# A change to a kernel

A Trainium2 kernel in Tile. Each change is traced through the code before it is run; then its result is given, and at the end why.

## The inputs

From the reference program:

~~~python
D_MODEL = 1024
BATCH = 1
SEQ = 2048
DEPTH = 1
DEC_BATCH = 1
DEC_SEQ = 64
PAST_LEN = 1024
CHUNK = 64
D_POOL = D_MODEL // 2
N_POOL_GROUPS = 4
POOL_GROUP = D_POOL // N_POOL_GROUPS
POOL_WINDOWS = (2, 4, 8, 16)
POOL_BUF = max(POOL_WINDOWS) - 1
D_LSTM = D_MODEL - D_POOL
N_HEADS = 4
HEAD_DIM = D_LSTM // N_HEADS
D_MIX = D_POOL + D_LSTM
D_IN = D_POOL + 4 * D_LSTM + 2 * N_HEADS
D_FF = 2816
CONV_W = 3
CONV_BUF = CONV_W - 1
EPS = 1e-6
kernel_name = 'hymba_pool_mlstm_convffn_stream'
_drawn_inputs = setup_inputs
def setup_inputs(seed: int = 0) -> dict:
    key = jax.random.key(seed)
    ks = jax.random.split(key, 32)
    f32 = jnp.float32
    nrm = lambda k, s, sc: jax.random.normal(k, s, f32) * sc
    b_i = nrm(ks[0], (DEPTH, N_HEADS), 0.1)
    b_f = jnp.linspace(3.0, 6.0, N_HEADS, dtype=f32)[None, :] + nrm(ks[1], (DEPTH, N_HEADS), 0.1)
    return {
        'x_prompt': nrm(ks[2], (BATCH, SEQ, D_MODEL), 1.0),
        'x_sample': nrm(ks[3], (DEC_BATCH, DEC_SEQ, D_MODEL), 1.0),
        'state_pool': nrm(ks[4], (DEPTH, DEC_BATCH, POOL_BUF, D_POOL), 1.0),
        'state_mlstm_C': nrm(ks[5], (DEPTH, DEC_BATCH, N_HEADS, HEAD_DIM, HEAD_DIM), 0.1),
        'state_mlstm_n': nrm(ks[6], (DEPTH, DEC_BATCH, N_HEADS, HEAD_DIM), 0.1),
        'state_mlstm_m': jax.random.uniform(ks[7], (DEPTH, DEC_BATCH, N_HEADS), f32, 0.0, 1.0),
        'state_conv': nrm(ks[8], (DEPTH, DEC_BATCH, CONV_BUF, 2 * D_FF), 1.0),
        'c_prompt': nrm(ks[9], (BATCH, D_MODEL), 1.0),
        'c_sample': nrm(ks[10], (DEC_BATCH, D_MODEL), 1.0),
        'w_ada': nrm(ks[11], (DEPTH, D_MODEL, 6 * D_MODEL), 0.5 * D_MODEL ** -0.5),
        'b_ada': nrm(ks[12], (DEPTH, 6 * D_MODEL), 0.01),
        'g_norm1': 1.0 + nrm(ks[13], (DEPTH, D_MODEL), 0.05),
        'w_in': nrm(ks[14], (DEPTH, D_MODEL, D_IN), D_MODEL ** -0.5),
        'b_gate': jnp.concatenate([b_i, b_f], -1),
        'w_pool': nrm(ks[15], (DEPTH, N_POOL_GROUPS, POOL_GROUP, POOL_GROUP), POOL_GROUP ** -0.5),
        's_pool': 1.0 + nrm(ks[16], (DEPTH, D_POOL), 0.05),
        'g_head': 1.0 + nrm(ks[17], (DEPTH, D_LSTM), 0.05),
        'w_out': nrm(ks[18], (DEPTH, D_MIX, D_MODEL), D_MIX ** -0.5),
        'g_norm2': 1.0 + nrm(ks[19], (DEPTH, D_MODEL), 0.05),
        'w_up': nrm(ks[20], (DEPTH, D_MODEL, 2 * D_FF), D_MODEL ** -0.5),
        'w_conv': nrm(ks[21], (DEPTH, CONV_W, 2 * D_FF), CONV_W ** -0.5),
        'b_conv': nrm(ks[22], (DEPTH, 2 * D_FF), 0.01),
        'w_down': nrm(ks[23], (DEPTH, D_FF, D_MODEL), D_FF ** -0.5),
        'g_final': 1.0 + nrm(ks[24], (D_MODEL,), 0.05),
    }
def setup_inputs(seed=0):
    import zlib
    import numpy as np
    out = dict(_drawn_inputs(seed))
    spreads = {}
    factors = {'state_pool': 3.271,
     'state_mlstm_m': 7.52,
     's_pool': 5.561,
     'g_head': 8.0,
     'b_conv': 34.177,
     'state_conv': 4.354}
    for name, (base, spread) in spreads.items():
        noise = np.random.default_rng([zlib.crc32(name.encode()), seed]).standard_normal(out[name].shape)
        drawn = base * np.exp(spread * noise) if base else spread * noise
        out[name] = __import__('jax').numpy.asarray(drawn.astype(out[name].dtype))
    for name, factor in factors.items():
        out[name] = (out[name] * factor).astype(out[name].dtype)
    return out
~~~

## The kernel

This version passes the check below. Parts that the changes do not touch are left out, as marked.

~~~python
from contextlib import ExitStack
import numpy as np
import concourse.bass as bass
import concourse.tile as tile
from concourse import mybir
from concourse._compat import with_exitstack
F32 = mybir.dt.float32
F32R = mybir.dt.float32r
AF = mybir.ActivationFunctionType
ALU = mybir.AluOpType
PSUM = bass.MemoryType.PSUM
DRAM = bass.MemoryType.DRAM
# ... lines 13 to 50 left out
def tile_layer(ctx: ExitStack, tc: tile.TileContext, xT, vecs, cst, rst, w_mod, w_ada, c_rows, w_qkou, w_v, w_pool,
# ... lines 52 to 54 left out
    cp = ctx.enter_context(tc.tile_pool(name="cp", bufs=1))
    wp = ctx.enter_context(tc.tile_pool(name="wp", bufs=WB))
    large, small, third = [ctx.enter_context(tc.tile_pool(name=nm, bufs=b, space=PSUM))
                           for nm, b in (("pl", 4), ("ps", 2), ("pt", 2))]
    turn = {"mm": [large] * 4, "m2": [small, small, third, third]}
    def bank(nm, shape=(P, 512)):
        q = turn[nm]
        q.append(q.pop(0))
        return q[-1].tile(list(shape), F32, tag="bank", name=nm)
    dr = ctx.enter_context(tc.tile_pool(name="dr", bufs=1, space=DRAM))
# ... lines 65 to 68 left out
    rctx, actx = ExitStack(), ExitStack()
    fctx = ctx.enter_context(ExitStack())
    sp = rctx.enter_context(tc.tile_pool(name="sp", bufs=5, side="right"))
    gap = rctx.enter_context(tc.tile_pool(name="gap", bufs=1, side="right"))
    gap = gap.tile([P, 56], F32, tag="gap", name="gap")
    mx = rctx.enter_context(tc.tile_pool(name="mx", bufs=KD, side="right"))
    hp = actx.enter_context(tc.tile_pool(name="hp", bufs=KD))
    sm = actx.enter_context(tc.tile_pool(name="sm", bufs=2))
# ... lines 77 to 99 left out
    live = [0]
# ... lines 101 to 103 left out
    x0, c0 = [[t[:, i * GT:(i + 1) * GT] for t in [big(mx.tile([P, 2, TMAX], F32R, tag="mx", name=f"mx{k}"))
                                                  for k in range(4)] for i in range(2)] for _ in range(2)]
# ... lines 106 to 130 left out
        return wp.tile([P, WN], F32, tag="raw", name="raw", bufs=RB)
# ... lines 132 to 182 left out
    for g in range(NG):
# ... lines 184 to 188 left out
        o.segs = [(0, GT, 0)] + ([(GT, TMAX, 1)] if o.last else [])
# ... lines 190 to 192 left out
        for bi, (lo, hi) in enumerate(o.blks):
            for (a, b, s) in o.segs:
# ... lines 195 to 249 left out
        held = None
# ... lines 251 to 287 left out
        u.at = pos[0]
# ... lines 289 to 368 left out
            if at == 4 and not quiet and not spare:
                tick(3)
            if spare and at in (1, 3, 4, 6):
                tick(1)
        for i in (1, 3):
            tick(i)
        for gen in list(bg[2]):
            if next(gen, 0) == 0:
                bg[2].remove(gen)
    def hl_tile(k):
        return hp.tile([P, 2, TMAX], F32R, tag="hl", name=f"hl{k}")
    def mx_tile(k):
        return mx.tile([P, 2, TMAX], F32R, tag="mx", name=f"mx{k}")
    def split(dst, src, w):
        act.activation(dst[:, 0, :w], src, AF.Copy)
        dve.tensor_tensor(out=dst[:, 1, :w], in0=src, in1=dst[:, 0, :w].bitcast(F32), op=ALU.subtract)
    def sq_acc(ssum, src, T, first):
        if first:
            act.activation(ssum[:, :T], src, AF.Square)
        else:
            s = scr()
            act.activation(s[:, :T], src, AF.Square)
            dve.tensor_tensor(out=ssum[:, :T], in0=ssum[:, :T], in1=s[:, :T], op=ALU.add)
    def ssum_tile():
        return sp.tile([P, TMAX], F32, tag="ssum", name="ssum", bufs=1)
    def rstd_cols(sums, o, out):
        ps = m2_ps()
        for ti, (lo, n, s) in enumerate(o.chunks):
            for i, t in enumerate(sums):
                pe.matmul(ps[:n, ti:ti + 1], t[:, lo:lo + n], ones[:, 0:1], start=(i == 0), stop=(i == len(sums) - 1))
        for (a, b, n, s) in o.tsegs:
            dve.tensor_scalar(out=out[:n, a:b], in0=ps[:n, a:b], scalar1=1.0 / D, scalar2=EPS,
                              op0=ALU.mult, op1=ALU.add)
            pool.tensor_tensor(out=out[:n, a:b], in0=out[:n, a:b], in1=half[:n, :b - a], op=ALU.pow)
    def rstd_rows(ssum, o, out, done):
        pt, R = m2_ps(), scr()
        for ti, (lo, n, s) in enumerate(o.chunks):
            c, d = ti % 4 * 32, ti // 4 * P
            pe.matmul(pt[c:c + 32, d:d + n], ones[:, 0:32], ssum[:, lo:lo + n], start=True, stop=True)
        dve.tensor_copy(R[:, :P], pt[:, :P])
        if o.last:
            dve.tensor_copy(R[:32, P:P + TS], pt[:32, P:P + TS])
        yield
        pt = m2_ps()
        pe.transpose(pt[:, :P], R[:, :P], ident)
        if o.last:
            pe.transpose(pt[:TS, P:P + 32], R[:32, P:P + TS], ident[:32, :32])
        pv = pt.rearrange("p (c t) -> p c t", t=32)
        for (a, b, n, s) in o.tsegs:
            dve.tensor_scalar(out=out[:n, a:b], in0=pv[:n, a:b, 0], scalar1=1.0 / D, scalar2=EPS,
                              op0=ALU.mult, op1=ALU.add)
            pool.tensor_tensor(out=out[:n, a:b], in0=out[:n, a:b], in1=half[:n, :b - a], op=ALU.pow)
        done.append(1)
    def bcast(rs, o, box):
        rb = sp.tile([P, TMAX], F32, tag="rb", name="rb", bufs=1)
        dg = scr()
        dh = sp.tile([P, TMAX], F32R, tag="scr", name="dh")
        dl = sp.tile([P, TMAX], F32R, tag="scr", name="dl")
        for (a, b, n, s) in o.tsegs:
            lo = a * P
            w = (b - a) * n
            v = dg[:n, lo:lo + w].rearrange("p (t c) -> p t c", c=n)
            dve.tensor_tensor(out=v, in0=ident[:n, :n].unsqueeze(1).broadcast_to([n, b - a, n]),
                              in1=rs[:n, a:b].unsqueeze(2).broadcast_to([n, b - a, n]), op=ALU.mult)
            act.activation(dh[:n, lo:lo + w], dg[:n, lo:lo + w], AF.Copy)
            dve.tensor_tensor(out=dl[:n, lo:lo + w], in0=dg[:n, lo:lo + w], in1=dh[:n, lo:lo + w].bitcast(F32),
                              op=ALU.subtract)
        yield
        yield
        for (a, b, n, s) in o.tsegs:
            lo = a * P
            w = (b - a) * n
            ps = m2_ps()
            pe.matmul(ps[:, :w], ones_r[:n, :], dh[:n, lo:lo + w], start=True, stop=False)
            pe.matmul(ps[:, :w], ones_r[:n, :], dl[:n, lo:lo + w], start=False, stop=True)
            act.activation(rb[:, lo:lo + w], ps[:, :w], AF.Copy)
        box.append(rb)
        yield
    def modulate(dst, x, k, rb, G, sh, o):
        t = scr()
        for (a, b, s) in o.segs:
            dve.scalar_tensor_tensor(out=t[:, a:b], in0=x[:, a:b], scalar=G[:, k, s:s + 1], in1=rb[:, a:b],
                                     op0=ALU.mult, op1=ALU.mult)
            act.activation(dst[:, 0, a:b], t[:, a:b], AF.Identity, bias=sh(k, s))
            dve.scalar_tensor_tensor(out=dst[:, 1, a:b], in0=t[:, a:b], scalar=sh(k, s),
                                     in1=dst[:, 0, a:b].bitcast(F32), op0=ALU.add, op1=ALU.subtract)
    x2d = dr.tile([KD, P, NTOK], F32, tag="x2d", name="x2d")
    h2d = dr.tile([KD, P, FT], F32, tag="h2d", name="h2d")
    Bd = dr.tile([len(BN), 4, P, 2, FH], F32, tag="Bd", name="Bd")
    RS2 = cp.tile([P, NCH], F32, tag="RS2", name="RS2")
    pool.memset(RS2, 0.0)
    RF = cp.tile([P, 6], F32, tag="RF", name="RF")
    pool.memset(RF, 0.0)
    def load_x(k, o):
        x = scr()
        nc.sync.dma_start(out=x[:, :o.T], in_=xT[k, :, o.t0:o.t0 + o.T])
        return x
    def norm_apply(o, box, h):
        xs = [big(hl_tile(k)) for k in range(KD)]
        for k, x in enumerate(xs):
            nc.sync.dma_start(out=x[:, :o.T], in_=xT[k, :, o.t0:o.t0 + o.T])
        yield
        for k, x in enumerate(xs):
            d = hl_tile(k)
            modulate(d, x, k, box[0], G1, sh1, o)
            h.append(d)
            if k != 3:
                yield
    def stat2(o, ssum):
        out = RS2[:, 4 * o.g:4 * o.g + len(o.chunks)]
        for _ in range(12):
            yield
        rstd_cols([ssum], o, out)
        yield
    def outproj(o, mix, between):
        order = [4, 5, 6, 7, 3, 2, 1, 0]
        ssum = None if o.last else ssum_tile()
        now = Urgent(nc.vector)
        nx = [load_x(n, o) for n in (0, 1)]
        for rows in [(0, 1)] + [(n,) for n in range(2, KD)]:
            xs = nx
            Ws = [Row() for _ in rows]
            pss = [[mm_ps() for _ in o.blks] for _ in rows]
            if len(rows) == 1:
                gemm(pss[0], Ws[0], mix, o, order=order, ups=(4,))
            else:
                for W, ps in zip(Ws, pss):
                    gemm(ps, W, mix, o, ks=order[:6], order=order)
                quiet.clear()
                for W, ps in zip(Ws, pss):
                    gemm(ps, W, mix, o, ks=order[6:], order=order, late=1)
            nx = [load_x(rows[-1] + 1, o)] if rows[-1] + 1 < KD else []
            for n, x, ps in zip(rows, xs, pss):
                for (bi, pa, pb, a, b, s) in o.pieces:
                    now.scalar_tensor_tensor(out=x[:, a:b], in0=ps[bi][:, pa:pb], scalar=gt1(n, s), in1=x[:, a:b],
                                             op0=ALU.mult, op1=ALU.add)
                nc.sync.dma_start(out=x2d[n, :, o.t0:o.t0 + o.T], in_=x[:, :o.T])
            if rows[0] == 0:
                between()
                if o.last:
                    ssum = fscr("ssum")
            for n, x in zip(rows, xs):
                sq_acc(ssum, x[:, :o.T], o.T, n == 0)
        if o.last:
            bg[0].append(stat2(o, ssum))
        else:
            side.append(rstd_rows(ssum, o, RS2[:, 4 * o.g:4 * o.g + len(o.chunks)], []))
    fgroups = []
    for g in range(NFG):
        o = Grp()
        o.g, o.t0, o.T = g, g * FT, FT
        o.last = g == NFG - 1
        o.segs = [(0, TP - o.t0, 0), (TP - o.t0, FT, 1)] if o.last else [(0, FT, 0)]
        o.pieces = [(i, max(a, i * FH) - i * FH, min(b, i * FH + FH) - i * FH, max(a, i * FH), min(b, i * FH + FH), s)
                    for i in range(2) for (a, b, s) in o.segs if max(a, i * FH) < min(b, i * FH + FH)]
        fgroups.append(o)
    B = []
    def fscr(dt=F32):
        if dt in ("rb", "ssum"):
            return spare[0].tile([P, FT], F32, tag=dt, name=dt)
        return spare[0].tile([P, FT], dt, tag="fscr", name="fscr", bufs=4)
    spare = []
    class Sums:
        def __init__(self):
            self.tiles = {}
        def make(self, nm, j):
# ... lines 535 to 619 left out
        after = dict(B11=[(b11, b12, b11)], B22=[(b12, b22, b12), (b22, b22, b11)], T1=[(b21, b21, b22)])
# ... lines 621 to 670 left out
    if True:
        a1 = actx.enter_context(tc.tile_pool(name="a1", bufs=1))
        a2 = actx.enter_context(tc.tile_pool(name="a2", bufs=2))
# ... lines 674 to 850 left out
            pr = third.tile([P, 512], F32, tag="bank", name="pr")
# ... lines 852 to 863 left out
            p2 = [third.tile([P, 512], F32, tag="bank", name="p2") for _ in range(2)]
# ... lines 865 to 903 left out
        ET = mybir.EngineType
        WPT = a1.tile([P, 512], F32, tag="WPT", name="WPT")
        junk.append(a1.tile([P, 512], F32, tag="junk", name="junk"))
# ... lines 907 to 964 left out
        def gate_rows(o, gt, cols):
# ... lines 966 to 997 left out
            for (a, b, s) in o.segs:
# ... lines 999 to 1066 left out
        def lstm(o, hd, qko, va, cols, mix):
# ... lines 1068 to 1071 left out
            at = a2.tile([P, TMAX], F32, tag="at", name="at")
# ... lines 1073 to 1145 left out
            sf = sm.tile([P, 5], F32, tag="sf", name="sf")
            for (a, b, n, s) in o.tsegs:
                den = nd[:n, a:b, 128]
                dve.tensor_tensor(out=sf[:n, a:b], in0=den, in1=den, op=ALU.mult)
                dve.tensor_tensor(out=sf[:n, a:b], in0=sf[:n, a:b], in1=CL[:n, a:b, 2, hd], op=ALU.max)
                dve.scalar_tensor_tensor(out=sf[:n, a:b], in0=sf[:n, a:b], scalar=EPS, in1=sq[:n, a:b],
                                         op0=ALU.mult, op1=ALU.add)
                pool.tensor_tensor(out=sf[:n, a:b], in0=sf[:n, a:b], in1=half[:n, :b - a], op=ALU.pow)
                hs = nd[:n, a:b, 0:128]
                dve.tensor_tensor(out=hs, in0=hs, in1=sf[:n, a:b].unsqueeze(2).broadcast_to([n, b - a, P]),
                                  op=ALU.mult)
            def end():
                hp = scr()
                for (a, b, n, s) in o.tsegs:
                    lo, w = a * P, (b - a) * n
                    ph = m2_ps() if o.last else mm_ps()
                    for ti in range(a, b):
                        c0 = (ti - a) * n
                        pe.transpose(ph[:, c0:c0 + n], nd[:n, ti, 0:128], ident[:n, :n])
                    act.activation(hp[:, lo:lo + w], ph[:, :w], AF.Copy, scale=GH[:, hd:hd + 1])
                dve.scalar_tensor_tensor(out=hp[:, :T], in0=th[:, :T], scalar=1.0, in1=hp[:, :T],
                                         op0=ALU.add, op1=ALU.mult)
                split(mix, hp[:, :T], T)
            if hd < NH - 1:
                ends.append(end)
            else:
                for _ in range(5 - len(o.segs)):
                    yield
                end()
            yield
        def poolmix(o, gi, ps, mix):
            act, dve = Urgent(nc.scalar), Urgent(nc.vector)
            w = 2 << gi
            u = a1.tile([P, UE], F32, tag="u", name="u")
            s1 = a1.tile([P, UE], F32, tag="s1", name="s1")
            s2 = a1.tile([P, UE], F32, tag="s2", name="s2")
            E = UE if o.last else 16 + GT
            pool.tensor_copy(u[:, 0:16], UH[:, 0, gi, :])
            uo = (16, GT + 32)
            for (bi, pa, pb, a, b, s) in o.pieces:
                d0 = uo[s] + a - (GT if s else 0)
                act.activation(u[:, d0:d0 + b - a], ps[bi][:, pa:pb], AF.Copy)
            if o.last:
                pool.tensor_copy(u[:, 16 + GT:32 + GT], UH[:, 1, gi, :])
                pool.tensor_copy(PO[:, 0, gi, :], u[:, GT + 1:GT + 16])
                pool.tensor_copy(PO[:, 1, gi, :], u[:, UE - 15:UE])
            else:
                pool.tensor_copy(UH[:, 0, gi, :], u[:, GT:GT + 16])
            cur, sh, st = u, 1, 1
            bufs = [s1, s2]
            for i in range(gi + 1):
                nx = bufs[i % 2]
                dve.tensor_tensor(out=nx[:, st:E], in0=cur[:, st:E], in1=cur[:, st - sh:E - sh], op=ALU.add)
                cur = nx
                sh *= 2
                st += sh
            yield
            df = scr()
            for (a, b, s) in o.segs:
                d0 = uo[s]
                n = b - a
                if o.g == 0:
                    dve.tensor_tensor(out=df[:, 0:16], in0=cur[:, 16:32],
                                      in1=C[:, C_CNT + 16 * gi:C_CNT + 16 * gi + 16], op=ALU.mult)
                    dve.tensor_tensor(out=df[:, 0:16], in0=df[:, 0:16], in1=u[:, 16:32], op=ALU.subtract)
                    a, d0, n = 16, 32, n - 16
                dve.scalar_tensor_tensor(out=df[:, a:b], in0=cur[:, d0:d0 + n], scalar=1.0 / w, in1=u[:, d0:d0 + n],
                                         op0=ALU.mult, op1=ALU.subtract)
            split(mix, df[:, :o.T], o.T)
            yield
        def nothing():
            pass
        def leave():
            drain(1, 2, 3, 4)
            nc.sync.dma_start(out=o_pool, in_=PO)
            nc.sync.dma_start(out=o_C[:, 0], in_=SP[0])
            nc.sync.dma_start(out=o_C[:, 1], in_=SN)
            nc.sync.dma_start(out=o_m[0], in_=M[:, GT:GT + 1])
            nc.sync.dma_start(out=o_m[1], in_=M[:, TMAX + 1:TMAX + 2])
            actx.close()
# ... lines 1226 to 1231 stand in the diff
                bg[4].append(weight_sums())
            if o.g > 0:
                bg[3].append(ada(2 + o.g))
            if o.g == 0:
                with tc.manual_schedule(engines={ET.PE, ET.Activation, ET.DVE, ET.Pool}):
                    ps_v = first()
                    dve.tensor_copy(M[:, GT + 1:GT + 2], RV[:, 2:3])
                    dve.tensor_scalar(out=GH, in0=V[:, V_GH:V_GH + NH], scalar1=0.5, scalar2=None, op0=ALU.mult)
# ... lines 1240 to 1245 stand in the diff
            if o.g == 0:
                t = scr()
                nc.sync.dma_start(out=t[:P, :NH], in_=cst[:P, NCST + 512:NCST + 512 + NH])
                dve.tensor_copy(E_r, t[:P, :NH])
            if o.g == 0:
                bg[3].append(ada(2, quarter))
            if o.last:
                xs = [t[:, j * FH:(j + 1) * FH] for t in [big(mx_tile(k)) for k in range(4)] for j in range(3)]
            elif o.g:
                xs = rows_of(groups[o.g + 1])
            mix = [None] * NH + [mx_tile(NH + hd) for hd in range(NH)]
            box, hn = [], []
            q1 = None
            for hd in range(NH):
                qko = proj_qko(o, h, q1)
                q1 = proj_q(o, h) if o.g == 0 and hd == 0 else None
                if o.g == 0 and hd == 0:
                    xs = rows_of(groups[1])
                    t = scr()
                    tc.keep_in_program_order(nc.sync.dma_start(out=t[:, :512], in_=w_pool.rearrange("p g c -> p (g c)")))
                    for gi in range(4):
                        act.activation(WPT[:, gi * P:(gi + 1) * P], t[:, gi * P:(gi + 1) * P], AF.Copy,
                                       scale=V[:, V_SP + gi:V_SP + gi + 1])
                    side.append(fold())
                if o.g == 1 and hd == 0:
                    nc.sync.dma_start(out=SS, in_=st_C)
                    nc.sync.dma_start(out=UH[:, 1], in_=st_pool)
                if hd == 0:
                    drain(0)
                bg[0].append(lstm(o, hd, qko, va, cols, mix[4 + hd]))
                if hd == 0:
                    if o.last:
                        bg[1].append(norm_h(fgroups[0], xs, lambda dt: sp.tile([P, TMAX], dt, tag="scr", name="scr")))
                    else:
                        bg[1].append(norm1(groups[o.g + 1], xs, box))
            drain(3)
            while side:
                extra()
            quiet.append(1)
            mix[:NH] = [mx_tile(gi) for gi in range(NH)]
            for gi in U_ORDER:
                ps = proj(o, h)
                pg = poolmix(o, gi, ps, mix[gi])
                next(pg)
                bg[2].append(pg)
            drain(1)
            if o.last:
                outproj(o, mix, leave)
            else:
                bg[1].append(norm_apply(groups[o.g + 1], box, hn))
# ... lines 1296 to 1301 stand in the diff
    turn.update(mm=[third] * 2 + [large] * 4, m2=[small] * 2)
    PT = TP - fgroups[-1].t0
    EX = 2 + PT + 2 + TS
    UC = f1.tile([P, 2 * NF, 2], F32, tag="UC", name="UC")
    pool.memset(UC, 0.0)
    OC = f2.tile([P, 2, 2 * NF, 2], F32, tag="OC", name="OC")
    ahead[:] = [7, 4, WB, 1]
    live[0] = sum(u.w is not None for u in pend)
    todo = []
    def do(n=1):
        for _ in range(n):
            if todo:
                todo.pop(0)()
    def both_of(a, b):
        return lambda: (a(), b())
    def ext_tile(o, f, tag):
        ext = f1.tile([P, EX], F32, tag="e" + tag, name="e" + tag, bufs=EB)
        pool.tensor_copy(ext[:, 0:2], UC[:, f, :])
        if o.last:
            pool.tensor_copy(ext[:, PT + 2:PT + 4], V[:, V_SC + 2 * f:V_SC + 2 * f + 2])
        return ext
    def wc(j, f):
        return V[:, V_WC + 44 * j + f:V_WC + 44 * j + f + 1]
    def conv_scale(o, f, ext, tag):
        if o.last:
            pool.tensor_copy(OC[:, 0, f, :], ext[:, PT:PT + 2])
            pool.tensor_copy(OC[:, 1, f, :], ext[:, EX - 2:EX])
        else:
            pool.tensor_copy(UC[:, f, :], ext[:, FT:FT + 2])
        E = EX - 2 if o.last else FT
        t = f1.tile([P, EX], F32, tag="t", name="t" + tag, bufs=3)
        act.activation(t[:, :E], ext[:, 2:2 + E], AF.Identity, scale=wc(2, f), bias=V[:, V_BC + f:V_BC + f + 1])
        return t
    def conv_tap(o, f, ext, t, j):
        E = EX - 2 if o.last else FT
        dve.scalar_tensor_tensor(out=t[:, :E], in0=ext[:, j:j + E], scalar=wc(j, f), in1=t[:, :E],
                                 op0=ALU.mult, op1=ALU.add)
    def spans(o, half):
        return [(pa, pb, a + 2 + 2 * s) for (i, pa, pb, a, b, s) in o.pieces if i == half]
    later = []
    def behind():
        while later:
            later.pop(0)()
    def product(bk, Bo, nm, first):
        pump()
        settle()
        U = get_unit()
        if first:
            bk.start(FH)
        for kc in range(4):
            for pi, (a, b) in enumerate(PASSES):
                pe.matmul(bk.t[:, :FH], U[:, a, kc * P:(kc + 1) * P], Bo.at(nm, kc, b),
                          start=(first and kc == 0 and pi == 0), stop=(kc == 3 and pi == 2), skip_group_check=not first)
            if kc % 2:
                tick(0)
        live[0] -= 1
        behind()
    def plus(o, half, ext, u, bk):
        for (a, b, d) in spans(o, half):
            dve.tensor_tensor(out=ext[:, d:d + b - a], in0=bk.t[:, a:b], in1=u[:, a:b], op=ALU.add)
    def copied(o, half, ext, bk):
        for (a, b, d) in spans(o, half):
            act.activation(ext[:, d:d + b - a], bk.t[:, a:b], AF.Copy)
    class Bank:
        wide = 0
        def __init__(self):
            self.t = mm_ps()
        def start(self, w):
            self.wide = w
    free = []
    def take(seeded=False):
        while len(free) + len(used) < 6:
            free.append(Bank())
        i = next((i for i, bk in enumerate(free) if bk.wide >= FH), 0) if seeded else 0
        bk = free.pop(i)
        used.append(bk)
        if seeded and bk.wide < FH:
            pe.matmul(bk.t[:, :FH], ones_r, B[-1].at("B11", 0, 0), start=True, stop=True)
            bk.start(FH)
        return bk
# ... lines 1382 to 1424 left out
    class Pair:
# ... lines 1426 to 1503 left out
        def gate(self):
# ... lines 1505 to 1508 left out
            for (a, b, s) in self.o.segs:
# ... lines 1510 to 1567 left out
        def split_hi(self):
            self.d = f2.tile([P, 2, FT], F32R, tag="av", name="av", bufs=AVB)
            for (a, b, s) in self.o.segs:
                act.activation(self.d[:, 0, a:b], self.tg[:, a + 2 * s:b + 2 * s], AF.Copy)
            self.av[self.i] = self.d
        def split_lo(self):
            for (a, b, s) in self.o.segs:
# ... lines 1575 to 1599 left out
        tiles = [(t, min(P, FT - t)) for t in range(0, FT, P)]
# ... lines 1601 to 1620 left out
        tiles = [(t, min(P, hi - t)) for t in range(lo, hi, P)]
# ... lines 1622 to 1692 left out
    ET = mybir.EngineType
    fctx.enter_context(tc.manual_schedule(engines={ET.PE, ET.Activation, ET.DVE, ET.Pool}))
    def rows_add(o, n, lo, hi, bk):
        for (a, b, s) in o.segs:
# ... lines 1697 to 1790 left out
    for o in fgroups:
        Bo = B[o.g]
        held = None
        for pi, part in enumerate(PARTS[o.g]):
# ... lines 1795 to 1849 left out
            def down_end(n, bks, secs):
# ... lines 1851 to 1856 left out
                if ends and n == KD - 1:
                    sq7 = fscr()
                    for (a, b, s) in o.segs:
# ... lines 1860 to 1979 left out
~~~

## The check

Each version is built for the chip and then run in the instruction-level simulator with its race detector on. The run must end, and the outputs must be finite and agree with the reference within bounds. A version can fail by a data race, a semaphore race, a deadlock, NaN or inf, wrong values, a read of memory that it has not written, or a refusal by the build. The simulator fills memory that was never written with NaN and refuses most reads of bytes that still belong to an earlier tile. Tile gives a tile its slot at its first write; tiles of one tag take their slots in the order in which the code first writes them, while other ready work may be reordered; a deadlock over slots is found when the kernel is built.

## Change 1, to the kernel above

~~~diff
--- before.py
+++ after.py
@@ -1226,6 +1226,7 @@
             spare.append(fctx.enter_context(tc.tile_pool(name="f1", bufs=1)))
             B.append(Sums())
             bg[1].append(norm_sums(fgroups[0], B[0], fscr))
+        ctl = ExitStack()
         for o in groups:
             drain(1)
             if o.g == 1:
@@ -1240,6 +1241,7 @@
                     small_inputs()
                     cols = []
                     va = proj_v(o, h, cols)
+                ctl.enter_context(tc.manual_schedule(engines={ET.DVE}))
             else:
                 cols = []
                 va = proj_v(o, h, cols)
@@ -1296,6 +1298,7 @@
                 outproj(o, mix, nothing)
             h = hn
         drain(1, 2, 3, 4)
+        ctl.close()
         rctx.close()
     f1 = spare[0]
     f2 = fctx.enter_context(tc.tile_pool(name="f2", bufs=1, side="right"))
~~~

### Trace

1. The diff, in order.
   - Hunk 1 creates `ctl = ExitStack()` before the group loop. It touches no memory.
   - Hunk 2, in group 0 after the first manual block, enters `tc.manual_schedule(engines={ET.DVE})`. It alters no tile, shape, tag or index; it fixes the order of the Vector queue.
   - Hunk 3 closes `ctl` after `drain(1, 2, 3, 4)`, before `rctx.close()`.

2. Scope. The context opens once, when `o.g == 0`, and stays open through all groups, including the call to `leave` in the last `outproj`. Inside it, DVE instructions are issued as the code writes them, while PE, Activation, Pool and the DMA queues remain free. The earlier `with` block has ended at its indentation, so the two contexts do not nest. The closing line runs before the FFN part enters its own manual schedule. No problem in nesting is printed.

3. New operands and names. `ctl` is bound before the loop, and `ET` is bound at `ET = mybir.EngineType` in the layer body. No instruction is added or retargeted, so hardware legality, space and written bytes are unchanged. Tile still derives every data wait.

4. What fixed order can change: does every slot wait clear if DVE must follow code order? A data dependency always points backward in code. A slot wait may point forward: a new tile's first write waits for all accessors of an old tile, and some may stand later in the code. A free DVE can run those first; a fixed one cannot.

5. Tag "scr", `bufs=5`, in `outproj`. First trip: x0 and x1 are loaded, then x2, then two `s` tiles in `sq_acc`. That makes five live from this code. The next load takes x0's slot, whose last reader, the square on ACT, is earlier in code. This closes for the printed lines; interleaved generators depend on lines left out.

6. Tag "mx", `bufs=KD`, KD = 1024/128 = 8. In the last group four `xs` tiles and four mix tiles fill it, then `mix[:NH]` asks for four more while `norm_h` may still be running. Where `norm_h` stands is left out, so this stays open.

7. Tag "hl", also `bufs=KD` = 8. `norm_apply` does `xs = [big(hl_tile(k)) for k in range(KD)]` and loads every one by DMA. All eight slots are then held by xs[0..7]. `d = hl_tile(k)` follows for k = 0 as a ninth tile, whose first write is `act.activation(dst[:, 0, a:b], ...)` in `modulate`. It needs one of the eight to be released.

8. An early call, for group 1: `o.segs = [(0, GT, 0)]`, one segment. DVE computes `t` from `x`, the last read of xs[0]; its slot frees; ACT writes d; DVE then writes `dst[:, 1]`. For k = 7 the same pattern holds. Code order suffices.

9. The call for the last group, issued from the group before it: `o.segs = [(0, GT, 0), (GT, TMAX, 1)]`. The code order at k = 0 is:
   - DVE: `t[:, 0:GT]` from `x[:, 0:GT]`.
   - ACT: `dst[:, 0, 0:GT]`, the first write of d0, needing a slot.
   - DVE: `dst[:, 1, 0:GT]`, reading `dst[:, 0, 0:GT]`.
   - ACT and DVE for segment 1, the DVE one first: `t[:, GT:TMAX]` from `x[:, GT:TMAX]`.

   xs[0] is not released until that segment-1 read.

10. Can another slot serve d0? xs[1..7] are read only by later `modulate` calls, also on DVE and later in code. None frees earlier.

11. The chain therefore closes. DVE's second instruction waits for ACT's write of d0; that waits for the release of xs[0]; that waits for the segment-1 DVE read; and that stands behind DVE's second instruction in the fixed queue. Before the change DVE could take the segment-1 read first: it writes other columns of `t` and needs only x, G and rb. The Trainium skill describes VectorE's queue as strict FIFO, so no hardware reordering undoes the cycle either.

12. Is the call inside the context? `bg[1].append(norm_apply(groups[o.g + 1], box, hn))` runs through ticks and `drain(1)` within the loop, before `ctl.close()`. It is inside, on every schedule.

13. Weighing. The cycle of step 11 is certain and arises when slots are assigned, so it precedes any simulated value. The open question in step 6 would be of the same kind. The forecast is a deadlock over the "hl" slots, found when the kernel is built.

Verdict before the run: it deadlocks (chance of passing: 5 in 100).

### Result

The version deadlocked.

~~~text
DeadlockException: Deadlock detected!
Tile u_7530 (needed by I-7533, InstTensorCopy from kernel.py::1183) is waiting for a slot of tag 'u' (without tag= or offset=, a tile's tag is its name) of pool 'a1' (bufs=1); all of that tag's slots are held by u_6039.
Tile hl0_5507 (needed by I-5510, InstActivation from kernel.py::452) is waiting for a slot of tag 'hl' of pool 'hp' (bufs=8); all of that tag's slots are held by hl0_5459, hl1_5460, hl2_5461, hl3_5462, hl4_5463, hl5_5464, hl6_5465, hl7_5466.
Tile raw_5682 (needed by I-5683, InstDMACopy from kernel.py::291) is waiting for a slot of tag 'raw' (without tag= or offset=, a tile's tag is its name) of pool 'wp' (bufs=5); all of that tag's slots are held by raw_5557, raw_5574, raw_5615, raw_5632, raw_5665.
Tile mx0_6228 (needed by I-6541, InstDMACopy from kernel.py::592) is waiting for a slot of tag 'mx' of pool 'mx' (bufs=8); all of that tag's slots are held by mx0_5151, mx1_5152, mx2_5153, mx3_5154, mx4_4387, mx5_4388, mx6_4389, mx7_4390.
Tile mm_5664 (needed by I-5670, InstMatmult from kernel.py::361) is waiting for a slot of tag 'bank' of pool 'pl' (bufs=4); all of that tag's slots are held by mm_5429, mm_5430, mm_5556, mm_5614.
If the tiles on a line above must be live at the same time, raise bufs= for their tag or give some of them another tag.
  line 1968, in kernel: with _tile.TileContext(nc) as tc:
~~~

## Trying a fix

Steps 9 to 11 found it: hl0_5507 (I-5510, line 452) is d0, and hl0_5459 to hl7_5466 are the eight xs. The repair can put xs[0]'s segment-1 read before Vector's wait on d0; splitting the loop in `modulate` does so for every caller.

~~~diff
--- before.py
+++ after.py
@@ -450,4 +450,5 @@
             dve.scalar_tensor_tensor(out=t[:, a:b], in0=x[:, a:b], scalar=G[:, k, s:s + 1], in1=rb[:, a:b],
                                      op0=ALU.mult, op1=ALU.mult)
+        for (a, b, s) in o.segs:
             act.activation(dst[:, 0, a:b], t[:, a:b], AF.Identity, bias=sh(k, s))
             dve.scalar_tensor_tensor(out=dst[:, 1, a:b], in0=t[:, a:b], scalar=sh(k, s),
~~~

Both reads of x now precede the first Vector instruction that needs d, so each xs slot frees before its d is demanded. The tiles, counts and values stay the same. The waits on u, raw, mx and mm may be consequences of the stalled Vector queue. The main risk is a hidden second cycle in the last group: `mix[:NH]` asks for mx slots while the left-out `norm_h` may still read its xs, as step 6 left open. Chance of passing: 66 in 100.

The patched version passed the check.

The pass confirms that the "hl" cycle was the fault and that the forecast's feared second cycle on mx did not appear; the patched version was not run on a chip. The patch cures the fault for the check and keeps the whole change. It gives up only the segment-0 subtract ahead of the segment-1 product. One more "hl" slot is another place to mend only if space for it is freed elsewhere, and it is untested.

## Why change 1 failed

The rule comes from the code and the message: `manual_schedule(engines={ET.DVE})` holds DVE to code order, and a tile gets its slot only when every access of the old one is done. So, where no other slot of the tag can be freed first, the accesses that free a slot may not stand behind a DVE instruction that waits for the new tile.

On a chip. The build stops while the instructions are being ordered, so no program exists and nothing reaches a chip.

The trace in hindsight. The forecast of a deadlock was right, and steps 9 to 11 decided it by the real cause.

Step 5 miscounts: `sq_acc` is called with `first` true for n = 0 and then takes no `s` tile, so the first trip makes one `s` tile and four "scr" tiles, not two and five. Counting this code alone, the load of x3 takes the fifth slot, and the `s` tile of the second trip is the first that needs a freed one, such as x0's. The conclusion for the printed lines still holds, because x0's last reader is earlier in code.

Step 6 stayed open because where `norm_h` stands is left out. Step 12 rested in part on `tick` and `drain`, whose bodies are not printed.

To carry over. When an engine is put into a fixed order, look on it for each instruction that writes a new tile first, or that waits, directly or through others, on another engine's first write into one. Check that some slot of that tile's tag can be freed by accesses none of which stands behind that instruction in the fixed order or waits on one that does. Where these instructions are in a loop, run its two-trip case by hand.
